# A change to a kernel

A Trainium2 kernel in Tile for eight cores. Each change is traced through the code before it is run; then its result is given, and at the end why.

## The inputs

From the reference program:

~~~python
D_MODEL = 1024
BATCH = 1
SEQ = 1024
DEPTH = 1
DEC_BATCH = 1
DEC_SEQ = 512
PAST_LEN = 128
MIX_WIDTH = D_MODEL
HY_WIDTH = MIX_WIDTH // 2
ML_WIDTH = MIX_WIDTH - HY_WIDTH
ML_HEADS = 4
ML_HEAD_DIM = ML_WIDTH // ML_HEADS
ML_CHUNK = 64
HY_ORDER = 2
HY_EMB = 33
HY_BANDS = (HY_EMB - 1) // 2
HY_FILTER_HIDDEN = 64
HY_DECAY_TARGET = 1e-2
HY_FAST_DECAY_PCT = 0.3
HY_SLOW_DECAY_PCT = 1.5
HY_MAX_DECAY = math.log(HY_DECAY_TARGET) / HY_FAST_DECAY_PCT
HY_MIN_DECAY = math.log(HY_DECAY_TARGET) / HY_SLOW_DECAY_PCT
D_FF = 2816
EPS = 1e-6
OFF_Q = 3 * HY_WIDTH
OFF_K = OFF_Q + ML_WIDTH
OFF_V = OFF_K + ML_WIDTH
OFF_O = OFF_V + ML_WIDTH
OFF_G = OFF_O + ML_WIDTH
N_GATE = 4 * ML_HEADS
P_IN = OFF_G + N_GATE
CONV_CH = OFF_V
kernel_name = "hyena_mlstm_parallel_encoder"
F32 = jnp.float32
_drawn_inputs = setup_float32
def setup_float32(seed: int = 0) -> dict:
    key = jax.random.key(0)
    ks = jax.random.split(key, 28)
    nrm = lambda k, shape, scale: jax.random.normal(k, shape, F32) * scale
    is_f = jnp.array([0.0, 1.0, 0.0, 1.0], F32)[None, :, None]
    gate_b = jnp.where(is_f > 0,
                       3.0 + 3.0 * jax.random.uniform(ks[5], (DEPTH, 4, ML_HEADS), F32),
                       0.1 * jax.random.normal(ks[6], (DEPTH, 4, ML_HEADS), F32)).reshape(DEPTH, N_GATE)
    return {
        "x_prompt": nrm(ks[0], (BATCH, SEQ, D_MODEL), 1.0),
        "x_sample": nrm(ks[1], (DEC_BATCH, DEC_SEQ, D_MODEL), 1.0),
        "norm1_g": 1.0 + nrm(ks[2], (DEPTH, D_MODEL), 0.02),
        "w_in": nrm(ks[3], (DEPTH, D_MODEL, P_IN), D_MODEL ** -0.5),
        "conv_w": nrm(ks[4], (DEPTH, 3, CONV_CH), 3 ** -0.5),
        "conv_b": nrm(ks[7], (DEPTH, CONV_CH), 0.02),
        "gate_b": gate_b,
        "filt_w1": nrm(ks[8], (DEPTH, HY_EMB, HY_FILTER_HIDDEN), HY_EMB ** -0.5),
        "filt_b1": nrm(ks[9], (DEPTH, HY_FILTER_HIDDEN), 0.1),
        "filt_freq1": 1.0 + nrm(ks[10], (DEPTH, HY_FILTER_HIDDEN), 0.1),
        "filt_w2": nrm(ks[11], (DEPTH, HY_FILTER_HIDDEN, HY_FILTER_HIDDEN), HY_FILTER_HIDDEN ** -0.5),
        "filt_b2": nrm(ks[12], (DEPTH, HY_FILTER_HIDDEN), 0.1),
        "filt_freq2": 1.0 + nrm(ks[13], (DEPTH, HY_FILTER_HIDDEN), 0.1),
        "filt_w3": nrm(ks[14], (DEPTH, HY_FILTER_HIDDEN, 2 * HY_ORDER * HY_WIDTH), HY_FILTER_HIDDEN ** -0.5),
        "hy_bias": nrm(ks[15], (DEPTH, HY_ORDER, HY_WIDTH), 0.1),
        "ml_norm_g": 1.0 + nrm(ks[16], (DEPTH, ML_WIDTH), 0.02),
        "w_out": nrm(ks[17], (DEPTH, MIX_WIDTH, D_MODEL), MIX_WIDTH ** -0.5),
        "norm2_g": 1.0 + nrm(ks[18], (DEPTH, D_MODEL), 0.02),
        "w_up": nrm(ks[19], (DEPTH, D_MODEL, 2 * D_FF), D_MODEL ** -0.5),
        "ffn_conv_w": nrm(ks[20], (DEPTH, 3, 2 * D_FF), 3 ** -0.5),
        "ffn_conv_b": nrm(ks[21], (DEPTH, 2 * D_FF), 0.02),
        "w_down": nrm(ks[22], (DEPTH, D_FF, D_MODEL), D_FF ** -0.5),
        "final_g": 1.0 + nrm(ks[23], (D_MODEL,), 0.02),
    }
def setup_float32(seed=0):
    import zlib
    import numpy as np
    out = dict(_drawn_inputs(seed))
    spreads = {}
    factors = {'ml_norm_g': 8.0, 'norm2_g': 4.641, 'ffn_conv_b': 4.463, 'final_g': 2.894}
    for name, (base, spread) in spreads.items():
        noise = np.random.default_rng([zlib.crc32(name.encode()), seed]).standard_normal(out[name].shape)
        drawn = base * np.exp(spread * noise) if base else spread * noise
        out[name] = __import__('jax').numpy.asarray(drawn.astype(out[name].dtype))
    for name, factor in factors.items():
        out[name] = (out[name] * factor).astype(out[name].dtype)
    return out
def setup_inputs():
    return {k: jnp.asarray(v).astype(jnp.bfloat16) for k, v in setup_float32(0).items()}
~~~

## The kernel

This version passes the check below. Parts that the changes do not touch are left out, as marked.

~~~python
import math
import ml_dtypes
import numpy as np
import concourse.bass as bass
import concourse.tile as tile
from concourse import mybir
BF = mybir.dt.bfloat16
F32 = mybir.dt.float32
AF = mybir.ActivationFunctionType
OP = mybir.AluOpType
NPBF = ml_dtypes.bfloat16
D = 1024
HY = 512
OFF_Q = 1536
OFF_K = 2048
OFF_V = 2560
OFF_O = 3072
OFF_G = 3584
DFF = 2816
EPS = 1e-6
SEQS = ((1024, 0, 1), (512, 1024, 1027))
XW = 1540
MAGIC = 12582912.0
GROUPS = [list(range(8))]
def input_shard_spec():
    return {
        "hy_bias": (None, None, ("core_a", "core_b", "hbm")),
        "ml_norm_g": (None, ("core_a", "core_b")),
    }
def _dft_tables():
    def make(L):
        H = L // 2
# ... lines 33 to 35 left out
        fec = np.cos(np.pi * k * (2 * n + 1) / L)
        fes = np.sin(np.pi * k * (2 * n + 1) / L)
        fes[:, 0] = alt
        foc = np.cos(np.pi * (2 * k + 1) * (2 * n + 1) / (2 * L))
        fos = np.sin(np.pi * (2 * k + 1) * (2 * n + 1) / (2 * L))
        kec = np.cos(2 * np.pi * k * n / L)
        kec[:, 0] *= 0.5
        kes = np.sin(2 * np.pi * k * n / L)
        kecn = kec[:, :256].copy()
        kecn[:, 0] = 0.5 * alt
        return dict(fec=fec, fes=fes, foc=foc, fos=fos, kec=kec, kes=kes, kecn=kecn,
                    iec=fec.T.copy(), ies=fes.T.copy())
# ... lines 48 to 50 left out
    return {k: np.ascontiguousarray(v).astype(NPBF) for k, v in t.items()}
def _zfeat():
    cols = []
    for L in (1024, 512):
        tt = np.linspace(0.0, 1.0, L)[:, None]
        fr = np.linspace(1e-4, 15, 16)
        ang = (2.0 * math.pi / L) * np.arange(L)[:, None] * fr[None]
        cols.append(np.concatenate([tt, np.cos(ang), -np.sin(ang)], -1).T)
    z = np.concatenate(cols, 1)
    hi = z.astype(NPBF)
    lo = (z - hi.astype(np.float64)).astype(NPBF)
    return np.concatenate([hi, lo], 0)
C_DEL, C_MASK, C_SEL, C_SELB, C_N = 0, 2, 258, 262, 774
def _percore():
    mx = math.log(1e-2) / 0.3
    mn = math.log(1e-2) / 1.5
# ... lines 67 to 94 left out
def kernel(tc, ins, outs):
    nc = tc.nc
    V, S, G, T, Y = nc.vector, nc.scalar, nc.gpsimd, nc.tensor, nc.sync
    pid = nc.partition_id()
# ... lines 99 to 105 left out
    conv_w, conv_b = ins["conv_w"][0], ins["conv_b"]
    gate_b = ins["gate_b"]
    tabs_np = _dft_tables()
    tabs_d = {k: nc.inline_tensor(v, name="tab_" + k) for k, v in tabs_np.items()}
    zf_d = nc.inline_tensor(_zfeat(), name="zfeat")
    pc_np, eb_np = _percore()
    pc_d = nc.inline_tensor(pc_np, name="percore")
    eb_d = nc.inline_tensor(eb_np, name="ebsel")
    id_d = nc.inline_tensor(np.eye(128).astype(NPBF), name="ident")
    alt = np.zeros((1, 256), NPBF)
    alt[0] = ((-1.0) ** np.arange(256)).astype(NPBF)
    alt[0, 0] = 0.5
    alt_d = nc.inline_tensor(alt, name="altrow")
    def colpart(ap, n):
        return ap.rearrange("(a p) n -> p a n", p=128) if n is None else ap
    from contextlib import ExitStack
    with ExitStack() as top:
        pool = lambda name, bufs=1, **kw: top.enter_context(tc.tile_pool(name=name, bufs=bufs, **kw))
        P0 = pool("persist")
        ident = P0.tile([128, 128], BF, name="ident_t")
        Y.dma_start(ident[:], id_d[:])
        cols = P0.tile([128, 40], F32, name="cols")
        pc = P0.tile([128, C_N], F32, name="pc")
        Y.dma_start(pc[:], pc_d[bass.ds(pid, 1)].rearrange("o p f -> (o p) f"))
        ebt = P0.tile([68, 196], BF, name="ebt")
        fcol = P0.tile([128, 4, 44], F32, name="fcol")
        ones = P0.tile([128, 128], BF, name="ones")
        V.memset(ones[:], 1.0)
        neghalf = P0.tile([128, 196], F32, name="neghalf")
        V.memset(neghalf[:], -0.5)
        pk_ml = P0.tile([128, 8, 100], BF, name="pk_ml")
        pk_hy = P0.tile([128, 8, 196], BF, name="pk_hy")
        rv_ml = P0.tile([128, 8, 100], BF, name="rv_ml")
        rv_hy = P0.tile([128, 8, 196], BF, name="rv_hy")
        def rsqrt_cols(out, ms):
            G.tensor_tensor(out, ms, neghalf[:ms.shape[0], :ms.shape[1]], OP.pow)
        with ExitStack() as mid, ExitStack() as late:
            mpool = lambda name, bufs=1, **kw: mid.enter_context(tc.tile_pool(name=name, bufs=bufs, **kw))
            ps = mpool("ps", space=bass.MemoryType.PSUM)
            psA = lambda shape, dt=F32: ps.tile(shape, dt, tag="A", bufs=3, name="psA")
            psT = lambda shape, dt=BF: ps.tile(shape, dt, tag="T", bufs=2, name="psT")
            psX = lambda shape, dt=F32: ps.tile(shape, dt, tag="X", bufs=3, name="psX")
            M = mpool("mix")
            FP = ExitStack()
            FL = FP.enter_context(tc.tile_pool(name="filt", bufs=1))
            inp = ExitStack()
            I = inp.enter_context(tc.tile_pool(name="inp", bufs=1, side="right"))
            rows = M.tile([40, 128], BF, name="rows")
            V.memset(rows[:], 0.0)
            p64 = pid * 64
            for o in range(2):
                Y.dma_start(rows[0:3, 64 * o:64 * o + 64], conv_w[:, bass.ds(p64 + HY * o, 64)])
                Y.dma_start(rows[3:4, 64 * o:64 * o + 64], conv_b[:, bass.ds(p64 + HY * o, 64)])
            Y.dma_start(rows[4:7, 0:64], conv_w[:, bass.ds(p64 + 2 * HY, 64)])
            Y.dma_start(rows[7:8, 0:64], conv_b[:, bass.ds(p64 + 2 * HY, 64)])
            h128 = head * 128
            Y.dma_start(rows[8:11, :], conv_w[:, bass.ds(h128 + OFF_Q, 128)])
            Y.dma_start(rows[11:12, :], conv_b[:, bass.ds(h128 + OFF_Q, 128)])
            Y.dma_start(rows[12:15, :], conv_w[:, bass.ds(h128 + OFF_K, 128)])
            Y.dma_start(rows[15:16, :], conv_b[:, bass.ds(h128 + OFF_K, 128)])
            Y.dma_start(rows[16:24, :], ins["norm1_g"].rearrange("o (a p) -> (o a) p", p=128))
            Y.dma_start(rows[24:32, :], ins["norm2_g"].rearrange("o (a p) -> (o a) p", p=128))
            for i, nm in enumerate(("filt_b1", "filt_freq1", "filt_b2", "filt_freq2")):
                for o in range(2):
                    G.dma_start(rows[32 + i:33 + i, 64 * o:64 * o + 64], ins[nm][:, :])
            Y.dma_start(rows[36:37, :].rearrange("o (a c) -> o a c", a=2), ins["hy_bias"][:, :, :])
            Y.dma_start(rows[37:38, :], ins["ml_norm_g"][:, :])
            for g, c in ((0, 64), (2, 68), (1, 96), (3, 100)):
                Y.dma_start(rows[38:39, c:c + 4], gate_b[:, 4 * g:4 * g + 4])
            pt = psT([128, 40])
            T.transpose(pt[:], rows[:], ident[:40, :40])
            V.tensor_copy(cols[:], pt[:])
            c1 = lambda i: cols[:, i:i + 1]
            zf = FL.tile([66, 1536], BF, name="zf")
            Y.dma_start(zf[:], zf_d[:])
            fw1 = FL.tile([66, 64], BF, name="fw1")
            for o in range(2):
                Y.dma_start(fw1[33 * o:33 * o + 33, :], ins["filt_w1"][0])
            fw2 = FL.tile([128, 128], BF, name="fw2")
            V.memset(fw2[:], 0.0)
            fw3 = FL.tile([128, 2, 2, 64], BF, name="fw3")
            w3 = ins["filt_w3"][0].rearrange("k (d o c) -> k d o c", d=2, o=2)
            for o in range(2):
                Y.dma_start(fw2[64 * o:64 * o + 64, 64 * o:64 * o + 64], ins["filt_w2"][0])
                for d in range(2):
                    Y.dma_start(fw3[64 * o:64 * o + 64, d], w3[:, d, :, bass.ds(p64, 64)])
            wA = I.tile([128, 8, 128], BF, name="wA")
            wB = I.tile([128, 8, 128], BF, name="wB")
            wQ = I.tile([128, 8, 128], BF, name="wQ")
            wK = I.tile([128, 8, 128], BF, name="wK")
            wV = I.tile([128, 8, 128], BF, name="wV")
            wO = I.tile([128, 8, 128], BF, name="wO")
            win = w_in.rearrange("(a p) n -> p a n", p=128)
            xt_tiles = []
            def load_x(i):
                t = I.tile([128, 1024], BF, tag="xin", bufs=3, name="xin")
                src = xp[128 * i:128 * i + 128, :] if i < 8 else xs_[128 * (i - 8):128 * (i - 8) + 128, :]
                Y.dma_start(t[:], src)
                return t
            V.memset(wB[:], 0.0)
            gts = I.tile([128, 8, 16], BF, name="gts")
            xt_tiles = [load_x(i) for i in range(2)]
            for o in range(2):
                Y.dma_start(wA[:, :, 64 * o:64 * o + 64], win[:, :, bass.ds(p64 + HY * o, 64)])
            Y.dma_start(wB[:, :, 0:64], win[:, :, bass.ds(p64 + 2 * HY, 64)])
            Y.dma_start(gts[:], win[:, :, OFF_G:OFF_G + 16])
            for wt, off in ((wK, OFF_K), (wV, OFF_V), (wQ, OFF_Q), (wO, OFF_O)):
                Y.dma_start(wt[:], win[:, :, bass.ds(h128 + off, 128)])
            for g, c in ((0, 64), (2, 68), (1, 96), (3, 100)):
                V.tensor_copy(wB[:, :, c:c + 4], gts[:, :, 4 * g:4 * g + 4])
            for wt in (wA, wB, wK, wV, wQ, wO):
                for k in range(8):
                    G.tensor_scalar(wt[:, k], wt[:, k], c1(16 + k), None, OP.mult)
            tab = {}
            for nm in ("kec", "kes", "kecn", "iec", "ies", "iec5", "ies5", "fec", "fes", "foc", "fos"):
                n, k = tabs_np[nm].shape
                tab[nm] = (FL if nm in ("kec", "kes", "kecn") else M).tile([128, n // 128, k], BF, name="t_" + nm)
            def load_tab(nm):
                Y.dma_start(tab[nm][:], tabs_d[nm].rearrange("(a p) k -> p a k", p=128))
            altrow = M.tile([1, 256], BF, name="altrow_t")
            Y.dma_start(altrow[:], alt_d[:])
            xT = I.tile([128, 8, XW], BF, name="xT")
            for c in (0, 1025, 1026, 1539):
                G.memset(xT[:, :, c:c + 1], 0.0)
            V1 = M.tile([128, 12, 129], BF, name="V1")
            G.memset(V1[:, :, 128:129], 1.0)
            def do_x(i, xt):
                sq = I.tile([128, 1024], BF, tag="sq", bufs=1, name="sq")
                ms = I.tile([128, 2], F32, tag="ms", bufs=4, name="ms")
                S.activation(sq[:], xt[:], AF.Square, scale=1.0 / 32.0, accum_out=ms[:, 0:1])
                V.tensor_scalar(ms[:, 0:1], ms[:, 0:1], EPS, None, OP.add)
                rsqrt_cols(ms[:, 1:2], ms[:, 0:1])
                xn = I.tile([128, 1024], BF, tag="xn", bufs=2, name="xn")
                V.tensor_scalar(xn[:], xt[:], ms[:, 1:2], None, OP.mult)
                tp = psT([128, 8, 128])
                for k in range(8):
                    T.transpose(tp[:, k], xn[:, 128 * k:128 * k + 128], ident[:])
                c = 1 + 128 * i if i < 8 else 1027 + 128 * (i - 8)
                V.tensor_copy(xT[:, 0:4, c:c + 128], tp[:, 0:4])
                S.copy(xT[:, 4:8, c:c + 128], tp[:, 4:8])
                pv = psA([128, 128])
                for k in range(8):
                    T.matmul(pv[:], xT[:, k, c:c + 128], wV[:, k], start=k == 0, stop=k == 7)
                S.copy(V1[:, i, 0:128], pv[:])
            it = FL.tile([128, 1024], F32, tag="it", name="it")
            G.iota(it[:], [[1, 1024]], base=0, channel_multiplier=0, allow_small_or_imprecise_dtypes=True)
            wind = FL.tile([128, 1536], BF, name="wind")
            S.activation(wind[:, 0:1024], it[:], AF.Exp, scale=pc[:, 0:1])
            S.activation(wind[:, 1024:1536], it[:, 0:512], AF.Exp, scale=pc[:, 1:2])
            fsc = M.tile([128, 4], F32, name="fsc")
            for l in range(2):
                V.tensor_scalar(fsc[:, 2 * l:2 * l + 1], c1(33 + 2 * l), 1.0 / (2 * math.pi), None, OP.mult)
                V.tensor_tensor(fsc[:, 2 * l + 1:2 * l + 2], fsc[:, 2 * l:2 * l + 1], c1(32 + 2 * l), OP.mult)
            hid = zf
            for l in range(2):
                u = FL.tile([128, 768], F32, tag="fu", name="fu")
                for a, n in ((0, 512), (512, 256)):
                    pu = psX([128, n])
                    if l == 0:
                        for o in range(2):
                            T.matmul(pu[64 * o:64 * o + 64], fw1[:], zf[:, 768 * o + a:768 * o + a + n], start=True, stop=True)
                    else:
                        T.matmul(pu[:], fw2[:], hid[:, a:a + n], start=True, stop=True)
                    V.tensor_scalar(u[:, a:a + n], pu[:], fsc[:, 2 * l:2 * l + 1], fsc[:, 2 * l + 1:2 * l + 2], OP.mult, OP.add)
                kk = FL.tile([128, 768], F32, name="fk", tag="fk", bufs=1)
                V.tensor_scalar(kk[:], u[:], MAGIC, MAGIC, OP.add, OP.subtract)
                V.tensor_tensor(u[:], u[:], kk[:], OP.subtract)
                hid = FL.tile([128, 768], BF, name="hid%d" % l)
                S.activation(hid[:], u[:], AF.Sin, scale=6.283185)
            hw = [FL.tile([128, 1536], BF, name="hw%d" % d) for d in range(2)]
            for d in range(2):
                for o, a, n in ((0, 0, 512), (0, 512, 256), (1, 0, 256), (1, 256, 512)):
                    ph = psX([128, n])
                    c = 768 * o + a
                    T.matmul(ph[:], fw3[64 * o:64 * o + 64, d].rearrange("k o c -> k (o c)"), hid[64 * o:64 * o + 64, a:a + n], start=True, stop=True)
                    V.tensor_tensor(hw[d][:, c:c + n], ph[:], wind[:, c:c + n], OP.mult)
            cwx = []
            KS = []
            for q, (L, t0, _) in enumerate(SEQS):
                H = L // 2
                NC = H // 128
                h0, h1 = hw[0][:, t0:t0 + L], hw[1][:, t0:t0 + L]
                G.memset(h1[:, 0:1], 0.0)
                ss = FL.tile([128, 4], F32, name="ss%d" % q)
                for d, hh in ((0, h0), (1, h1)):
                    sqd = FL.tile([128, 1024], BF, tag="sqd", bufs=1, name="sqd")
                    S.activation(sqd[:, :L], hh, AF.Square, accum_out=ss[:, d:d + 1])
                V.tensor_tensor(ss[:, 0:1], ss[:, 0:1], ss[:, 1:2], OP.add)
                rsqrt_cols(ss[:, 1:2], ss[:, 0:1])
                V.tensor_tensor(ss[:, 2:3], ss[:, 0:1], ss[:, 1:2], OP.mult)
                V.scalar_tensor_tensor(h0[:, 0:1], ss[:, 2:3], c1(36), h0[:, 0:1], OP.mult, OP.add)
                cw = M.tile([128, 4], F32, name="cwx%d" % q)
                V.tensor_scalar(cw[:], cols[:, 0:4], ss[:, 1:2], 1.0 / L, OP.mult, OP.mult)
                cwx.append(cw)
                sd = [FL.tile([128, 1024], BF, tag="sd%d" % i, bufs=1, name="sd") for i in range(2)]
                V.tensor_tensor(sd[0][:, :L], h0, h1, OP.add)
                V.tensor_tensor(sd[1][:, :L], h0, h1, OP.subtract)
                KT = []
                for src, op in ((0, OP.add), (0, OP.subtract), (1, OP.subtract), (1, OP.add)):
                    f = FL.tile([128, 512], BF, tag="kf", bufs=2, name="kf")
# ... lines 306 to 314 left out
                    kt = FL.tile([128, 4, 128], BF, tag="kt%d" % len(KT), name="kt")
                    S.copy(kt[:, :NC], tp[:])
                    KT.append(kt)
                tp = psT([1, 128])
                T.transpose(tp[:], sd[0][:, H:H + 1], ident[:])
                sH = FL.tile([1, 128], BF, tag="sH", name="sH")
                V.tensor_copy(sH[:], tp[:])
                KR = M.tile([128, 2, NC, 128], BF, name="KR%d" % q)
                KI = M.tile([128, 2, NC, 128], BF, name="KI%d" % q)
                KC = M.tile([128, 2, NC, 128], BF, name="KC%d" % q)
                KS.append((KR, KI, KC))
                st = 2 if q else 1
                kec = lambda n, k, nm: tab[nm][:, n, 128 * st * k:128 * st * (k + 1):st]
                if q == 0:
                    for nm in ("kec", "kes", "kecn", "iec", "ies"):
                        load_tab(nm)
                    koc, kos = tab["iec"], tab["ies"]
                else:
                    for nm in ("iec5", "ies5"):
                        load_tab(nm)
                    koc, kos = tab["iec5"], tab["ies5"]
                specs = (
                    (KT[0], lambda n, k: kec(n, k, "kec"), True),
                    (KT[2], lambda n, k: kec(n, k, "kes"), False),
                    (KT[1], lambda n, k: koc[:, n, 128 * k:128 * k + 128], False),
                    (KT[3], lambda n, k: kos[:, n, 128 * k:128 * k + 128], False),
                )
                for si, (kt, tf, extra) in enumerate(specs):
                    pk = psX([128, NC, 128])
                    for k in range(NC):
                        for n in range(NC):
                            T.matmul(pk[:, k], tf(n, k), kt[:, n], start=n == 0, stop=n == NC - 1 and not extra)
                        if extra:
                            T.matmul(pk[:, k], altrow[0:1, (0 if k == 0 else 128):(0 if k == 0 else 128) + 128], sH[:], start=False, stop=True)
# ... lines 349 to 364 left out
            uA = M.tile([128, XW], BF, name="uA")
            uB = M.tile([64, XW], BF, name="uB")
            uK = M.tile([128, XW], BF, name="uK")
            uQ = M.tile([128, 800], BF, name="uQ")
# ... lines 369 to 371 left out
            gI = M.tile([128, 1024], F32, name="gI")
            gF = M.tile([128, 1024], F32, tag="g2", name="gF")
            G.memset(gI[:], 0.0)
            G.memset(gF[:], 0.0)
            for g in range(3):
                for i in range(4 * g, 4 * g + 4):
                    xt = xt_tiles[i]
                    if i + 2 < 12:
                        xt_tiles.append(load_x(i + 2))
                    do_x(i, xt)
                c = 1 + 512 * g if g < 2 else 1027
                for wt, u in ((wB, uB), (wA, uA), (wK, uK)):
                    pa = psA([128, 512])
                    for k in range(8):
                        T.matmul(pa[:], wt[:, k], xT[:, k, c:c + 512], start=k == 0, stop=k == 7)
                    S.copy(u[:, c:c + 512], pa[:u.shape[0], :])
                    if wt is wB:
                        lo = 512 * (g % 2)
                        pb = 64 * (g // 2)
                        L = 512 if g == 2 else 1024
                        for dst, r0 in ((gI, 64), (gF, 96)):
                            b = cols[r0:r0 + 8, 38:39]
                            S.activation(dst[pb:pb + 8, lo:lo + 512], pa[r0:r0 + 8, :], AF.Identity, bias=b)
                            hi = L - lo
                            e = hi - 513
                            rev = dst[pb + 32:pb + 40, hi - 1:(e if e >= 0 else None):-1]
                            S.activation(rev, pa[r0:r0 + 8, :], AF.Identity, bias=b)
                if g == 0:
                    for nm in ("fec", "fes"):
                        load_tab(nm)
                if g == 1:
                    for nm in ("foc", "fos"):
                        load_tab(nm)
            xq = I.tile([128, 8, 800], BF, name="xq")
            def picked(base, lo, w, c0, c1_):
                v = base[..., lo:lo + 16 * w] if len(base.shape) == 2 else base[:, :, lo:lo + 16 * w]
                if len(base.shape) == 2:
                    return v.rearrange("p (b h c) -> p b h c", h=2, c=w)[:, :, bass.ds(half, 1), c0:c1_].squeeze(2)
                return v.rearrange("p k (b h c) -> p k b h c", h=2, c=w)[:, :, :, bass.ds(half, 1), c0:c1_].squeeze(3)
            xqp = xq[:, :, 0:528].rearrange("p k (b c) -> p k b c", c=66)
            xqs = xq[:, :, 528:800].rearrange("p k (b c) -> p k b c", c=34)
# ... lines 413 to 421 left out
            so = M.tile([128, 768], BF, name="so")
# ... lines 423 to 433 left out
            R = late.enter_context(tc.tile_pool(name="lateR", bufs=1, side="right", reuse_waits="tile"))
            wo_ml = R.tile([128, 4, 1024], BF, name="wo_ml")
            wo_hy = R.tile([128, 8, 1024], BF, name="wo_hy")
            xo_p = R.tile([128, 1024], BF, name="xo_p")
            xo_s = R.tile([68, 1024], BF, name="xo_s")
            fin_g = R.tile([128, 1024], BF, name="fin_g")
# ... lines 440 to 452 left out
            def load_wup(pool_, g):
                t = pool_.tile([128, 8, 2, 256], BF, name="wup%d" % g)
                for vg in range(2):
                    Y.dma_start(t[:, :, vg], wsrc[:, :, DFF * vg + 256 * g:DFF * vg + 256 * g + 256])
                wup.append(t)
            for g in range(1):
                load_wup(R, g)
            def conv(dst, u0, u1, u2, cw):
                V.tensor_scalar(dst, u1, cw[1], cw[3], OP.mult, OP.add)
                V.scalar_tensor_tensor(dst, u0, cw[0], dst, OP.mult, OP.add)
                V.scalar_tensor_tensor(dst, u2, cw[2], dst, OP.mult, OP.add)
            cl = lambda i, n=128: [cols[:n, i + j:i + j + 1] for j in range(4)]
            vc = M.tile([64, 1536], BF, name="vc")
            xc = M.tile([128, 1536], BF, name="xc")
            kT = M.tile([128, 1536], BF, name="kT")
            qT = M.tile([128, 768], BF, name="qT")
# ... lines 469 to 479 left out
            ga = M2.tile([128, 1024], F32, tag="g3", name="ga")
            gb = M2.tile([128, 1024], F32, name="gb")
# ... lines 482 to 485 left out
            zero = M.tile([128, 1], F32, name="zero")
# ... lines 487 to 492 left out
            mN = M.tile([128, 1024], F32, tag="g2", name="mN")
            bN = M2.tile([128, 1024], F32, name="bN")
            aN = None
            for dst, src, sc in ((mN, ga, -1.0), (bN, gb, -1.0), (None, gI, 1.0)):
                if dst is None:
                    aN = dst = M2.tile([128, 1024], F32, tag="g3", name="aN")
# ... lines 499 to 503 left out
            acol = M.tile([128, 12, 2], F32, name="acol")
# ... lines 505 to 509 left out
            bq = M2.tile([128, 768], F32, name="bq")
            mq = M2.tile([128, 768], F32, name="mq")
# ... lines 512 to 514 left out
            emc = M.tile([128, 6, 2], F32, name="emc")
# ... lines 516 to 520 left out
            NMD = M2.tile([128, 4, 768], F32, name="NMD")
            NM = [NMD[:, d] for d in range(2)]
            ND = [NMD[:, 2 + d] for d in range(2)]
# ... lines 524 to 531 left out
            def hyena(q):
                L, t0, _ = SEQS[q]
                H = L // 2
                NC = H // 128
                KR, KI, KC = KS[q]
# ... lines 537 to 544 left out
                F = W2.tile([128, 512], BF, tag="hyF", bufs=2, name="hyF")
# ... lines 546 to 551 left out
                fa = W2.tile([64, 2, 512], BF, tag="hyfa", bufs=1, name="hyfa")
                G.tensor_tensor(fa[:, 0, :H], x1[:, 0:H], rev(x1), OP.add)
                G.tensor_tensor(fa[:, 1, :H], x1[:, 0:H], rev(x1), OP.subtract)
                for o in range(2):
# ... lines 556 to 558 left out
                    pmt = W2.tile([128, 4, 128], BF, tag="pmt", name="pmt")
# ... lines 560 to 567 left out
                    xrb = W2.tile([128, 2, NC, 64], BF, tag="xrb", bufs=1, name="xrb")
                    xib = W2.tile([128, 2, NC, 64], BF, tag="xib", bufs=1, name="xib")
                    S.copy(xrb[:], xr[:])
                    V.tensor_copy(xib[:], xi[:])
                    tt = [W2.tile([128, 2, NC, 64], BF, tag="t%d" % i, bufs=1, name="tt") for i in range(4)]
# ... lines 573 to 583 left out
                    P_, M_ = pp[b0:b0 + 64, :H], pmm[b0:b0 + 64, :H]
# ... lines 585 to 592 left out
                    if o == 0:
                        zz = [W2.tile([64, 512], BF, tag="zz%d" % i, bufs=1, name="zz") for i in range(4)]
# ... lines 595 to 598 left out
                        F = W2.tile([128, 512], BF, tag="hyF", bufs=2, name="hyF")
                        V.tensor_tensor(F[0:64, :H], zz[0][:, :H], zz[1][:, :H], OP.add)
                        V.tensor_tensor(F[64:128, :H], zz[2][:, :H], zz[3][:, :H], OP.add)
                    else:
                        mb = W2.tile([128, 512], BF, tag="hymb", bufs=1, name="hymb")
                        S.copy(mb[64:128, :H], M_)
                        sa = W2.tile([128, 2, 512], BF, tag="hysa", bufs=1, name="hysa")
# ... lines 606 to 619 left out
            Pm = M2.tile([128, 2, 8, 512], BF, name="Pm")
            Ps = M2.tile([128, 2, 4, 256], BF, name="Ps")
            for q, (L, t0, _) in enumerate(SEQS):
                NB = L // 128
                TQ = L // 2
                PP = Ps if q else Pm
                qo = 512 * q
                for j in range(NB):
# ... lines 628 to 630 left out
                    E = W2.tile([128, 2, 512], F32, tag="E", bufs=2, name="E")
# ... lines 632 to 643 left out
                for k in range(NB // 2):
# ... lines 645 to 650 left out
                    dn = W2.tile([128, 8], F32, tag="dn", name="dn")
# ... lines 652 to 654 left out
                    hm = W2.tile([128, 128], F32, tag="hm", name="hm")
                    S.activation(hm[:], pv[:, 0, 0:128], AF.Copy, scale=dn[:, 2:3])
                    V.scalar_tensor_tensor(hm[:], pv[:, 1, 0:128], dn[:, 3:4], hm[:], OP.mult, OP.add)
                    sqm = W2.tile([128, 128], BF, tag="sqm", name="sqm")
# ... lines 659 to 661 left out
                    ym = W2.tile([128, 128], BF, tag="ym", name="ym")
# ... lines 663 to 675 left out
            frow = M.tile([44, 4, 128], BF, name="frow")
# ... lines 677 to 689 left out
            lpool = lambda name, bufs=1, **kw: late.enter_context(tc.tile_pool(name=name, bufs=bufs, **kw))
            Fp = lpool("ffn", reuse_waits="tile")
            F2 = lpool("ffn2", bufs=2)
            ps2 = lpool("ps2", space=bass.MemoryType.PSUM)
            WU = ExitStack()
            WP = WU.enter_context(tc.tile_pool(name="wup", bufs=1, reuse_waits="tile"))
            for g in range(1, 11):
                load_wup(WP, g)
            wdn = Fp.tile([128, 22, 1024], BF, name="wdn")
# ... lines 699 to 701 left out
            ya = Fp.tile([128, 4, 196], BF, name="ya")
# ... lines 703 to 707 left out
            x2 = Fp.tile([128, 8, 196], BF, name="x2")
            x2g = Fp.tile([128, 8, 196], BF, name="x2g")
            h2 = Fp.tile([128, 8, 196], BF, name="h2")
            sq2 = Fp.tile([128, 8, 196], BF, name="sq2")
            r2 = Fp.tile([128, 196], F32, name="r2")
            r2b = Fp.tile([128, 196], BF, name="r2b")
            py = [ps2.tile([128, 2, 256], F32, tag="py", bufs=4, name="py") for i in range(4)]
            for c in range(8):
                o = py[c // 2][:, c % 2, 0:196]
                dc = slice(128 * c, 128 * c + 128)
                T.matmul(o, xo_s[:, dc], ebt[:], start=True, stop=False)
                T.matmul(o[:, 1:129], xo_p[:, dc], ident[:], start=False, stop=False)
                for R in range(8):
                    T.matmul(o, wo_hy[64:128, R, dc], rv_hy[64:128, R, :], start=False, stop=False)
                for h in range(4):
                    T.matmul(o, wo_ml[:, h, dc], ya[:, h, :], start=False, stop=h == 3)
            pss = ps2.tile([128, 196], F32, name="pss")
            for c in range(8):
# ... lines 726 to 728 left out
                T.matmul(pss[:], ones[:], sq2[:, c], start=c == 0, stop=c == 7)
                S.activation(x2g[:, c], o, AF.Copy, scale=cols[:, 24 + c:25 + c])
            V.tensor_scalar(r2[:], pss[:], EPS, None, OP.add)
            rsqrt_cols(r2b[:], r2[:])
            for c in range(8):
                V.tensor_tensor(h2[:, c], x2g[:, c], r2b[:], OP.mult)
            act = Fp.tile([128, 22, 194], BF, name="act")
            for j in range(22):
                g, jj = j // 2, j % 2
                pu = ps2.tile([128, 2, 196], F32, tag="pu", bufs=3, name="pu")
                acc = F2.tile([128, 2, 194], F32, tag="acc", name="acc")
# ... lines 740 to 748 left out
                sg = F2.tile([128, 194], F32, tag="sg", name="sg")
# ... lines 750 to 752 left out
            EP = lpool("every", reuse_waits="tile")
            sets = ((0, 128, 1), (130, 64, 131))
            po = [[ps2.tile([128, 512], F32, tag="py", bufs=4, name="po") for _ in range(2)] for _ in sets]
# ... lines 756 to 759 left out
            fo = [EP.tile([128, 1024], BF, name="fo%d" % si) for si in range(2)]
            every = [EP.tile([128, 8, 1024], BF, name="every%d" % si) for si in range(2)]
            for si, (a, m, xa) in enumerate(sets):
                fs = Fp.tile([128, 4], F32, name="fs%d" % si)
# ... lines 764 to 766 left out
                for nh in range(2):
                    sf = F2.tile([128, 512], BF, tag="sf", name="sf")
# ... lines 769 to 779 left out
~~~

## The check

Each version is built for the chip and then run in the instruction-level simulator with its race detector on. The run must end, and the outputs must be finite and agree with the reference within bounds. A version can fail by a data race, a semaphore race, a deadlock, NaN or inf, wrong values, a read of memory that it has not written, or a refusal by the build. The simulator fills memory that was never written with NaN and refuses most reads of bytes that still belong to an earlier tile. Tile gives a tile its slot at its first write; tiles of one tag take their slots in the order in which the code first writes them, while other ready work may be reordered; a deadlock over slots is found when the kernel is built.

## Change 1, to the kernel above

~~~diff
--- before.py
+++ after.py
@@ -116,8 +116,6 @@
     alt[0] = ((-1.0) ** np.arange(256)).astype(NPBF)
     alt[0, 0] = 0.5
     alt_d = nc.inline_tensor(alt, name="altrow")
-    def colpart(ap, n):
-        return ap.rearrange("(a p) n -> p a n", p=128) if n is None else ap
     from contextlib import ExitStack
     with ExitStack() as top:
         pool = lambda name, bufs=1, **kw: top.enter_context(tc.tile_pool(name=name, bufs=bufs, **kw))
@@ -125,13 +123,14 @@
         ident = P0.tile([128, 128], BF, name="ident_t")
         Y.dma_start(ident[:], id_d[:])
         cols = P0.tile([128, 40], F32, name="cols")
+        fcl = P0.tile([128, 12], F32, name="fcl")
         pc = P0.tile([128, C_N], F32, name="pc")
-        Y.dma_start(pc[:], pc_d[bass.ds(pid, 1)].rearrange("o p f -> (o p) f"))
+        G.dma_start(pc[:], pc_d[bass.ds(pid, 1)].rearrange("o p f -> (o p) f"))
         ebt = P0.tile([68, 196], BF, name="ebt")
         fcol = P0.tile([128, 4, 44], F32, name="fcol")
         ones = P0.tile([128, 128], BF, name="ones")
         V.memset(ones[:], 1.0)
-        neghalf = P0.tile([128, 196], F32, name="neghalf")
+        neghalf = P0.tile([128, 1], F32, name="neghalf")
         V.memset(neghalf[:], -0.5)
         pk_ml = P0.tile([128, 8, 100], BF, name="pk_ml")
         pk_hy = P0.tile([128, 8, 196], BF, name="pk_hy")
@@ -150,45 +149,46 @@
             FL = FP.enter_context(tc.tile_pool(name="filt", bufs=1))
             inp = ExitStack()
             I = inp.enter_context(tc.tile_pool(name="inp", bufs=1, side="right"))
-            rows = M.tile([40, 128], BF, name="rows")
-            V.memset(rows[:], 0.0)
             p64 = pid * 64
-            for o in range(2):
-                Y.dma_start(rows[0:3, 64 * o:64 * o + 64], conv_w[:, bass.ds(p64 + HY * o, 64)])
-                Y.dma_start(rows[3:4, 64 * o:64 * o + 64], conv_b[:, bass.ds(p64 + HY * o, 64)])
-            Y.dma_start(rows[4:7, 0:64], conv_w[:, bass.ds(p64 + 2 * HY, 64)])
-            Y.dma_start(rows[7:8, 0:64], conv_b[:, bass.ds(p64 + 2 * HY, 64)])
             h128 = head * 128
-            Y.dma_start(rows[8:11, :], conv_w[:, bass.ds(h128 + OFF_Q, 128)])
-            Y.dma_start(rows[11:12, :], conv_b[:, bass.ds(h128 + OFF_Q, 128)])
-            Y.dma_start(rows[12:15, :], conv_w[:, bass.ds(h128 + OFF_K, 128)])
-            Y.dma_start(rows[15:16, :], conv_b[:, bass.ds(h128 + OFF_K, 128)])
-            Y.dma_start(rows[16:24, :], ins["norm1_g"].rearrange("o (a p) -> (o a) p", p=128))
-            Y.dma_start(rows[24:32, :], ins["norm2_g"].rearrange("o (a p) -> (o a) p", p=128))
-            for i, nm in enumerate(("filt_b1", "filt_freq1", "filt_b2", "filt_freq2")):
-                for o in range(2):
-                    G.dma_start(rows[32 + i:33 + i, 64 * o:64 * o + 64], ins[nm][:, :])
-            Y.dma_start(rows[36:37, :].rearrange("o (a c) -> o a c", a=2), ins["hy_bias"][:, :, :])
-            Y.dma_start(rows[37:38, :], ins["ml_norm_g"][:, :])
-            for g, c in ((0, 64), (2, 68), (1, 96), (3, 100)):
-                Y.dma_start(rows[38:39, c:c + 4], gate_b[:, 4 * g:4 * g + 4])
-            pt = psT([128, 40])
-            T.transpose(pt[:], rows[:], ident[:40, :40])
-            V.tensor_copy(cols[:], pt[:])
-            c1 = lambda i: cols[:, i:i + 1]
             zf = FL.tile([66, 1536], BF, name="zf")
             Y.dma_start(zf[:], zf_d[:])
             fw1 = FL.tile([66, 64], BF, name="fw1")
+            rows1 = M.tile([12, 128], BF, name="rows1")
             for o in range(2):
-                Y.dma_start(fw1[33 * o:33 * o + 33, :], ins["filt_w1"][0])
+                S.dma_start(fw1[33 * o:33 * o + 33, :], ins["filt_w1"][0])
+            for i, nm in enumerate(("filt_b1", "filt_freq1", "filt_b2", "filt_freq2")):
+                S.dma_start(rows1[8 + i:9 + i, :].rearrange("o (a c) -> o a c", a=2), ins[nm][:, :].unsqueeze(1).to_broadcast([1, 2, 64]))
+            S.dma_start(rows1[0:8, :], ins["norm1_g"].rearrange("o (a p) -> (o a) p", p=128))
             fw2 = FL.tile([128, 128], BF, name="fw2")
             V.memset(fw2[:], 0.0)
             fw3 = FL.tile([128, 2, 2, 64], BF, name="fw3")
             w3 = ins["filt_w3"][0].rearrange("k (d o c) -> k d o c", d=2, o=2)
             for o in range(2):
-                Y.dma_start(fw2[64 * o:64 * o + 64, 64 * o:64 * o + 64], ins["filt_w2"][0])
-                for d in range(2):
-                    Y.dma_start(fw3[64 * o:64 * o + 64, d], w3[:, d, :, bass.ds(p64, 64)])
+                S.dma_start(fw2[64 * o:64 * o + 64, 64 * o:64 * o + 64], ins["filt_w2"][0])
+            for d in range(2):
+                for o in range(2):
+                    G.dma_start(fw3[64 * o:64 * o + 64, d], w3[:, d, :, bass.ds(p64, 64)])
+            rows = M.tile([40, 128], BF, name="rows")
+            V.memset(rows[:], 0.0)
+            o2 = lambda a: a.rearrange("t (o c) -> t o c", o=2)
+            G.dma_start(o2(rows[0:3, :]), o2(conv_w[:, 0:2 * HY])[:, :, bass.ds(p64, 64)])
+            G.dma_start(o2(rows[3:4, :]), o2(conv_b[:, 0:2 * HY])[:, :, bass.ds(p64, 64)])
+            G.dma_start(rows[36:37, :].rearrange("o (a c) -> o a c", a=2), ins["hy_bias"][:, :, :])
+            for g, c in ((0, 64), (1, 96)):
+                G.dma_start(o2(rows[38:39, c:c + 8]), gate_b.rearrange("o (u g c) -> o u g c", u=2, g=2)[:, :, g, :])
+            G.dma_start(rows[4:7, 0:64], conv_w[:, bass.ds(p64 + 2 * HY, 64)])
+            G.dma_start(rows[7:8, 0:64], conv_b[:, bass.ds(p64 + 2 * HY, 64)])
+            G.dma_start(rows[8:11, :], conv_w[:, bass.ds(h128 + OFF_Q, 128)])
+            G.dma_start(rows[11:12, :], conv_b[:, bass.ds(h128 + OFF_Q, 128)])
+            G.dma_start(rows[12:15, :], conv_w[:, bass.ds(h128 + OFF_K, 128)])
+            G.dma_start(rows[15:16, :], conv_b[:, bass.ds(h128 + OFF_K, 128)])
+            G.dma_start(rows[24:32, :], ins["norm2_g"].rearrange("o (a p) -> (o a) p", p=128))
+            G.dma_start(rows[37:38, :], ins["ml_norm_g"][:, :])
+            pt = psT([128, 12])
+            T.transpose(pt[:], rows1[:], ident[:12, :12])
+            V.tensor_copy(fcl[:], pt[:])
+            c1 = lambda i: cols[:, i:i + 1]
             wA = I.tile([128, 8, 128], BF, name="wA")
             wB = I.tile([128, 8, 128], BF, name="wB")
             wQ = I.tile([128, 8, 128], BF, name="wQ")
@@ -198,24 +198,26 @@
             win = w_in.rearrange("(a p) n -> p a n", p=128)
             xt_tiles = []
             def load_x(i):
-                t = I.tile([128, 1024], BF, tag="xin", bufs=3, name="xin")
+                t = I.tile([128, 1024], BF, tag="xin", bufs=8, name="xin")
                 src = xp[128 * i:128 * i + 128, :] if i < 8 else xs_[128 * (i - 8):128 * (i - 8) + 128, :]
                 Y.dma_start(t[:], src)
-                return t
+                xt_tiles.append(t)
             V.memset(wB[:], 0.0)
             gts = I.tile([128, 8, 16], BF, name="gts")
-            xt_tiles = [load_x(i) for i in range(2)]
+            def scale_w(wt):
+                V.tensor_tensor(wt[:], wt[:], fcl[:, 0:8].unsqueeze(2).to_broadcast([128, 8, 128]), OP.mult)
+            load_x(0)
+            load_x(1)
+            Y.dma_start(wV[:], win[:, :, bass.ds(h128 + OFF_V, 128)])
+            load_x(2)
+            load_x(3)
+            Y.dma_start(wB[:, :, 0:64], win[:, :, bass.ds(p64 + 2 * HY, 64)])
+            Y.dma_start(gts[:], win[:, :, OFF_G:OFF_G + 16])
             for o in range(2):
                 Y.dma_start(wA[:, :, 64 * o:64 * o + 64], win[:, :, bass.ds(p64 + HY * o, 64)])
-            Y.dma_start(wB[:, :, 0:64], win[:, :, bass.ds(p64 + 2 * HY, 64)])
-            Y.dma_start(gts[:], win[:, :, OFF_G:OFF_G + 16])
-            for wt, off in ((wK, OFF_K), (wV, OFF_V), (wQ, OFF_Q), (wO, OFF_O)):
-                Y.dma_start(wt[:], win[:, :, bass.ds(h128 + off, 128)])
-            for g, c in ((0, 64), (2, 68), (1, 96), (3, 100)):
-                V.tensor_copy(wB[:, :, c:c + 4], gts[:, :, 4 * g:4 * g + 4])
-            for wt in (wA, wB, wK, wV, wQ, wO):
-                for k in range(8):
-                    G.tensor_scalar(wt[:, k], wt[:, k], c1(16 + k), None, OP.mult)
+            Y.dma_start(wK[:], win[:, :, bass.ds(h128 + OFF_K, 128)])
+            for i in range(4, 8):
+                load_x(i)
             tab = {}
             for nm in ("kec", "kes", "kecn", "iec", "ies", "iec5", "ies5", "fec", "fes", "foc", "fos"):
                 n, k = tabs_np[nm].shape
@@ -224,19 +226,31 @@
                 Y.dma_start(tab[nm][:], tabs_d[nm].rearrange("(a p) k -> p a k", p=128))
             altrow = M.tile([1, 256], BF, name="altrow_t")
             Y.dma_start(altrow[:], alt_d[:])
+            for nm in ("kec", "kes", "kecn", "iec", "ies"):
+                load_tab(nm)
+            for i in range(8, 12):
+                load_x(i)
+            for nm in ("iec5", "ies5"):
+                load_tab(nm)
+            for wt, off in ((wQ, OFF_Q), (wO, OFF_O)):
+                Y.dma_start(wt[:], win[:, :, bass.ds(h128 + off, 128)])
+            for nm in ("fec", "fes", "foc", "fos"):
+                load_tab(nm)
             xT = I.tile([128, 8, XW], BF, name="xT")
             for c in (0, 1025, 1026, 1539):
                 G.memset(xT[:, :, c:c + 1], 0.0)
             V1 = M.tile([128, 12, 129], BF, name="V1")
             G.memset(V1[:, :, 128:129], 1.0)
-            def do_x(i, xt):
+            def x_norm(i):
+                xt = xt_tiles[i]
                 sq = I.tile([128, 1024], BF, tag="sq", bufs=1, name="sq")
                 ms = I.tile([128, 2], F32, tag="ms", bufs=4, name="ms")
                 S.activation(sq[:], xt[:], AF.Square, scale=1.0 / 32.0, accum_out=ms[:, 0:1])
                 V.tensor_scalar(ms[:, 0:1], ms[:, 0:1], EPS, None, OP.add)
                 rsqrt_cols(ms[:, 1:2], ms[:, 0:1])
-                xn = I.tile([128, 1024], BF, tag="xn", bufs=2, name="xn")
-                V.tensor_scalar(xn[:], xt[:], ms[:, 1:2], None, OP.mult)
+                V.tensor_scalar(xt[:], xt[:], ms[:, 1:2], None, OP.mult)
+            def x_proj(i):
+                xn = xt_tiles[i]
                 tp = psT([128, 8, 128])
                 for k in range(8):
                     T.transpose(tp[:, k], xn[:, 128 * k:128 * k + 128], ident[:])
@@ -254,10 +268,9 @@
             S.activation(wind[:, 1024:1536], it[:, 0:512], AF.Exp, scale=pc[:, 1:2])
             fsc = M.tile([128, 4], F32, name="fsc")
             for l in range(2):
-                V.tensor_scalar(fsc[:, 2 * l:2 * l + 1], c1(33 + 2 * l), 1.0 / (2 * math.pi), None, OP.mult)
-                V.tensor_tensor(fsc[:, 2 * l + 1:2 * l + 2], fsc[:, 2 * l:2 * l + 1], c1(32 + 2 * l), OP.mult)
-            hid = zf
-            for l in range(2):
+                V.tensor_scalar(fsc[:, 2 * l:2 * l + 1], fcl[:, 9 + 2 * l:10 + 2 * l], 1.0 / (2 * math.pi), None, OP.mult)
+                V.tensor_tensor(fsc[:, 2 * l + 1:2 * l + 2], fsc[:, 2 * l:2 * l + 1], fcl[:, 8 + 2 * l:9 + 2 * l], OP.mult)
+            def layer(l, hid):
                 u = FL.tile([128, 768], F32, tag="fu", name="fu")
                 for a, n in ((0, 512), (512, 256)):
                     pu = psX([128, n])
@@ -272,16 +285,19 @@
                 V.tensor_tensor(u[:], u[:], kk[:], OP.subtract)
                 hid = FL.tile([128, 768], BF, name="hid%d" % l)
                 S.activation(hid[:], u[:], AF.Sin, scale=6.283185)
+                return hid
             hw = [FL.tile([128, 1536], BF, name="hw%d" % d) for d in range(2)]
-            for d in range(2):
-                for o, a, n in ((0, 0, 512), (0, 512, 256), (1, 0, 256), (1, 256, 512)):
-                    ph = psX([128, n])
-                    c = 768 * o + a
-                    T.matmul(ph[:], fw3[64 * o:64 * o + 64, d].rearrange("k o c -> k (o c)"), hid[64 * o:64 * o + 64, a:a + n], start=True, stop=True)
-                    V.tensor_tensor(hw[d][:, c:c + n], ph[:], wind[:, c:c + n], OP.mult)
+            def layer3(hid):
+                for d in range(2):
+                    for o, a, n in ((0, 0, 512), (0, 512, 256), (1, 0, 256), (1, 256, 512)):
+                        ph = psX([128, n])
+                        c = 768 * o + a
+                        T.matmul(ph[:], fw3[64 * o:64 * o + 64, d].rearrange("k o c -> k (o c)"), hid[64 * o:64 * o + 64, a:a + n], start=True, stop=True)
+                        V.tensor_tensor(hw[d][:, c:c + n], ph[:], wind[:, c:c + n], OP.mult)
             cwx = []
             KS = []
-            for q, (L, t0, _) in enumerate(SEQS):
+            def spectrum(q):
+                L, t0, _ = SEQS[q]
                 H = L // 2
                 NC = H // 128
                 h0, h1 = hw[0][:, t0:t0 + L], hw[1][:, t0:t0 + L]
@@ -325,14 +341,7 @@
                 KS.append((KR, KI, KC))
                 st = 2 if q else 1
                 kec = lambda n, k, nm: tab[nm][:, n, 128 * st * k:128 * st * (k + 1):st]
-                if q == 0:
-                    for nm in ("kec", "kes", "kecn", "iec", "ies"):
-                        load_tab(nm)
-                    koc, kos = tab["iec"], tab["ies"]
-                else:
-                    for nm in ("iec5", "ies5"):
-                        load_tab(nm)
-                    koc, kos = tab["iec5"], tab["ies5"]
+                koc, kos = (tab["iec5"], tab["ies5"]) if q else (tab["iec"], tab["ies"])
                 specs = (
                     (KT[0], lambda n, k: kec(n, k, "kec"), True),
                     (KT[2], lambda n, k: kec(n, k, "kes"), False),
@@ -373,12 +382,29 @@
             gF = M.tile([128, 1024], F32, tag="g2", name="gF")
             G.memset(gI[:], 0.0)
             G.memset(gF[:], 0.0)
+            hid = layer(0, zf)
+            x_norm(0)
+            x_norm(1)
+            hid = layer(1, hid)
+            scale_w(wV)
+            for g, c in ((0, 64), (2, 68), (1, 96), (3, 100)):
+                V.tensor_copy(wB[:, :, c:c + 4], gts[:, :, 4 * g:4 * g + 4])
+            x_norm(2)
+            x_proj(0)
+            layer3(hid)
+            x_norm(3)
+            x_proj(1)
+            for wt in (wB, wA, wK):
+                scale_w(wt)
+            pt = psT([128, 40])
+            T.transpose(pt[:], rows[:], ident[:40, :40])
+            V.tensor_copy(cols[:], pt[:])
             for g in range(3):
                 for i in range(4 * g, 4 * g + 4):
-                    xt = xt_tiles[i]
-                    if i + 2 < 12:
-                        xt_tiles.append(load_x(i + 2))
-                    do_x(i, xt)
+                    if i + 2 < 12 and i >= 2:
+                        x_norm(i + 2)
+                    if i >= 2:
+                        x_proj(i)
                 c = 1 + 512 * g if g < 2 else 1027
                 for wt, u in ((wB, uB), (wA, uA), (wK, uK)):
                     pa = psA([128, 512])
@@ -396,12 +422,10 @@
                             e = hi - 513
                             rev = dst[pb + 32:pb + 40, hi - 1:(e if e >= 0 else None):-1]
                             S.activation(rev, pa[r0:r0 + 8, :], AF.Identity, bias=b)
-                if g == 0:
-                    for nm in ("fec", "fes"):
-                        load_tab(nm)
-                if g == 1:
-                    for nm in ("foc", "fos"):
-                        load_tab(nm)
+                if g < 2:
+                    spectrum(g)
+            scale_w(wQ)
+            scale_w(wO)
             xq = I.tile([128, 8, 800], BF, name="xq")
             def picked(base, lo, w, c0, c1_):
                 v = base[..., lo:lo + 16 * w] if len(base.shape) == 2 else base[:, :, lo:lo + 16 * w]
@@ -729,7 +753,8 @@
                 T.matmul(pss[:], ones[:], sq2[:, c], start=c == 0, stop=c == 7)
                 S.activation(x2g[:, c], o, AF.Copy, scale=cols[:, 24 + c:25 + c])
             V.tensor_scalar(r2[:], pss[:], EPS, None, OP.add)
-            rsqrt_cols(r2b[:], r2[:])
+            S.activation(r2[:], r2[:], AF.Sqrt)
+            V.reciprocal(r2b[:], r2[:])
             for c in range(8):
                 V.tensor_tensor(h2[:, c], x2g[:, c], r2b[:], OP.mult)
             act = Fp.tile([128, 22, 194], BF, name="act")
~~~

### Trace

1. The hunks in order.
 - `colpart` is removed.
 - `fcl` [128,12] F32 is added; `pc` is loaded from the GpSimd queue; `neghalf` shrinks from [128,196] to [128,1].
 - `rows` loses rows 16-23 (norm1_g) and 32-35 (filter vectors). These go into a new `rows1` [12,128], transposed into `fcl`. The other row loads move to GpSimd, some merged.
 - `xin` goes from 3 to 8 buffers; loads are reordered; `scale_w` on VectorE replaces the GpSimd scaling loop; table loads move up.
 - `do_x` splits into `x_norm` (in place) and `x_proj`; tag `xn` goes.
 - `layer`, `layer3` and `spectrum` become functions, called later; `cols` is filled later.
 - The FFN rsqrt becomes ScalarE `Sqrt` plus VectorE `reciprocal`.

2. `neghalf`. `rsqrt_cols` slices `neghalf[:ms.shape[0], :ms.shape[1]]`. The printed callers left are `ms[:, 0:1]` and `ss[:, 0:1]`, both one column. The only printed 196-wide caller, `rsqrt_cols(r2b[:], r2[:])`, is replaced. Calls in lines 659-661 and 769-779 are left out; nothing is guessed about them.

3. `rows1`. Rows 0-7 come from norm1_g; rows 8+i from b1, freq1, b2, freq2. All twelve rows are written over 128 columns: the vectors fill [1,2,64] from `[1,64].unsqueeze(1).to_broadcast([1, 2, 64])`. A DMA source may repeat. So `fcl[:, 0:8]` is norm1_g; 8 and 10 are biases, 9 and 11 frequencies. `fsc` reads `9 + 2 * l` as frequency and `8 + 2 * l` as bias: l=0 gives 9, 8; l=1 gives 11, 10. These match the old columns 33, 32 and 35, 34. The transpose gives 12 bf16 per partition, an even, contiguous run, so each element lands at its own address under the paired-word rule in the Trainium skill's PSUM page.

4. `rows`. Does any later reader want a row now left zero? Rows 16-23 and 32-35 keep the memset zeros. Printed readers of `cols` use 0:4, 36, 38 and 24+c; `cl(i)` calls lie in omitted lines but are conv groups. No printed reader of 16-23 or 32-35 survives.

5. Merged loads. `o2(conv_w[:, 0:2 * HY])` is [3,2,512], sliced by `bass.ds(p64, 64)` to [3,2,64]; element (t,o,c) is channel 512*o + p64 + c, as the old loop had. The gate row: `gate_b` splits with u=2, g=2, c=4, offset 8u+4g+c. For g=0 the blocks are 0 and 2, placed at 64 and 68; for g=1, blocks 1 and 3, at 96 and 100. Same as the old list. Everything is bf16, so no cast arises, and plain copies are allowed from SP, ACT and GpSimd alike. `V.memset(rows[:], 0.0)` precedes the loads in code, and Tile records the overlap as a dependency.

6. `cols` moved. Its write is now `V.tensor_copy(cols[:], pt[:])` just before the g loop. First readers: gate bias `cols[r0:r0 + 8, 38:39]` inside the loop, then `c1(36)` and `cols[:, 0:4]` in `spectrum`. The code before it (`layer`, `layer3`, `scale_w`, `fsc`) reads `fcl`, `fsc`, `wind`, `fw3`. No read precedes the write.

7. Weight scaling. `fcl[:, 0:8].unsqueeze(2).to_broadcast([128, 8, 128])` pairs column k with slice k, equal to the old `c1(16 + k)`. Both inputs are in SBUF from partition 0, so the two-quadrant hang rule is not met. `wV` is scaled before `x_proj(0)`. `wB` gets its gate copies from `gts` first, then `scale_w(wB)` covers all 128 columns, gates included, once. `wA` and `wK` follow before the loop; `wQ`, `wO` after it, ahead of the omitted projections. No weight is scaled twice.

8. x tiles. `load_x` appends in the order 0,1,2,3,4..7,8..11, so `xt_tiles[i]` is tile i. Before the loop: norm 0,1,2; proj 0; norm 3; proj 1. In the loop, i=0,1 do nothing; i=2 gives norm 4, proj 2; i=3 norm 5, proj 3; i=9 norm 11, proj 9; i=10,11 proj only. Every tile gets one norm before one proj. Block g=0 uses columns 1..512, filled by tiles 0-3. In place, `Square` reads xt before the multiply overwrites it, and the multiply reads and writes identical addresses, not a shifted overlap.

9. Slots of `xin`. With 8 buffers, load 8 waits for the release of tile 0, whose last reader is the transposes of `x_proj(0)`. Can that need a Y transfer behind load 8? `x_proj(0)` needs tile 0, `ident`, `wV` and `fcl`; all transfers are ahead of load 8 or on the ACT queue. Tile 3's release (load 11) needs `x_proj(3)`. On the way lie `layer`, `layer3`, `wB`, `wA`, `wK` and `cols`, from earlier Y loads or GpSimd loads. Behind load 8 sit `iec5`, `ies5`, `wQ`, `wO`, `fec`..`fos`, first needed by `spectrum(1)` or later. `spectrum(0)` needs kec, kes, kecn, iec, ies, all ahead of load 8. There is no cycle.

10. PSUM tags. The banks remain A 3, T 2, X 3. T order is now fcl, proj 0, proj 1, cols, proj 2..., each read by a copy soon after. X goes to layer 0, layer 1, layer3, then `spectrum`; each `psX` tile is consumed before a third successor. Interleaving x work between these users adds no use that holds two T slots while awaiting a third in the printed lines.

11. `spectrum` as function. Its body keeps indentation; `h0`, `h1`, `KT`, `kec`, `koc` are local, and the lambdas run inside the call. `KS` and `cwx` are appended in order 0, 1. `hw` is complete, from `layer3`, before the first call. `layer(l, hid)` takes `zf` then hid0 and returns the new tile. `FL` must still be open at the calls; the line closing `FP` is not printed, so nothing is concluded from it.

12. Space. `xin` adds 10240 bytes, `xn` gives back 4096, `neghalf` about 768; `rows1` and `fcl` add about 320. Printed tiles with 32-byte rounding, taking the L=1024 tables as 512x512 (`kecn` 512x256) and the L=512 pair as 256x256: P0 14464, M 72672, FL 49344, I 68544, total 205024. Against about 208 KiB, about 7,800 bytes remain. Omitted lines may hold more, so the full total cannot be formed; the printed part fits.

13. FFN rsqrt. `r2` is F32 [128,196] with EPS added; `Sqrt` runs in place on SBUF, then `V.reciprocal(r2b[:], r2[:])` writes bf16. That is the pairing the Trainium skill's ScalarE page recommends instead of `Rsqrt`; the shipped sqrt fit measured 58 ULP, far below bf16 rounding. It is elementwise, so no low-precision accumulation occurs. `r2b` is then read by the unchanged multiply.

14. Forecast. No fault stands on the printed lines. The riskiest access is load 8 into tile 0's slot, closed by `x_proj(0)` depending only on transfers ahead of it. Remaining doubt lies in unseen lines: where `FP` closes, hidden widths passed to `rsqrt_cols`, and hidden space. A pass is expected.

Verdict before the run: it passes the check (chance of passing: 82 in 100).

### Result

The version was refused by the build.

~~~text
ValueError: Not accumulating in float32! This might be a precision bug. Fix or silence `with nc.allow_low_precision(reason=...):`
~~~

## Trying a fix

The message is the build's precision guard and is printed without a line number or tile name, so the line has to be found by elimination. The change adds one kind of compute call that the passing version does not show: `V.reciprocal(r2b[:], r2[:])`. Its output `r2b` is BF, while its input `r2` is F32. The `pow` that it replaces also wrote `r2b`, through `G.tensor_tensor`, and was accepted; so were the BF outputs of `tensor_scalar` and `tensor_tensor`. The guard therefore likely tests the output dtype of `reciprocal` itself, although that instruction sums nothing, which step 13 took as sufficient. The repair can give `reciprocal` an F32 output and round afterwards. `r2` is F32 and is dead after this use, so it can hold the result, and a copy fills `r2b`. No other printed line calls `reciprocal`.

~~~diff
--- before.py
+++ after.py
@@ -755,5 +755,6 @@
             V.tensor_scalar(r2[:], pss[:], EPS, None, OP.add)
             S.activation(r2[:], r2[:], AF.Sqrt)
-            V.reciprocal(r2b[:], r2[:])
+            V.reciprocal(r2[:], r2[:])
+            V.tensor_copy(r2b[:], r2[:])
             for c in range(8):
                 V.tensor_tensor(h2[:, c], x2g[:, c], r2b[:], OP.mult)
~~~

The reciprocal then reads and writes F32 at identical addresses, and `tensor_copy` makes the one rounding to BF that `h2` read before. No tile or byte is added, and `Sqrt` stays in place of `pow`. The first fault arose while the code was being traced, so slot allocation, deadlock, space and race checks of the moved loads have not yet run. The place where `FP` closes remains unseen. These doubts outweigh any from the patch, yet a pass is more likely. Chance of passing: 80 in 100.

The patched version passed the check.

The pass confirms that the reciprocal's bf16 output was the fault and that the slot, space and race checks accept the moved loads; the patched version was not run on a chip. The patch cures the fault for the check: `reciprocal` now writes F32 and `tensor_copy` rounds. It adds one VectorE instruction on 196 columns and gives up no part of the change. That no other printed line calls `reciprocal` holds; left-out lines remain unseen.

## Why change 1 failed

The deciding rule comes from the message and from the pass of the patch, since the message names no instruction: the builder's low-precision check wants a float32 output from a reciprocal, although it sums nothing along the free dimension, unless `nc.allow_low_precision` surrounds it. Before the change the same bf16 tile was written by `rsqrt_cols(r2b[:], r2[:])`, a `G.tensor_tensor` with `OP.pow`, which the builder accepted. The repair gives the check the float32 output that it asks for, without `nc.allow_low_precision`. It does not make the result more precise: VectorE computes in fp32, and either form rounds the reciprocal to bf16 once before `h2` is formed, so the patch only satisfies the check.

On a chip. The build refuses this version, so no program exists and nothing reaches a chip.

The trace in hindsight. Step 13 is wrong. It saw "`V.reciprocal(r2b[:], r2[:])` writes bf16" and closed with "It is elementwise, so no low-precision accumulation occurs", assuming that the builder's check covers only real sums. A new VectorE operation with a bf16 output was the place at risk; that the check covers it is shown by the message together with the pass of the patch. The step's citation of the ScalarE page covers the choice of functions, not the output dtype; that page puts the reciprocal first and the `Sqrt` after it, while the kernel takes them the other way round.

Step 9 is slightly off in saying that what lies on the way to `x_proj(3)` comes from earlier Y loads or GpSimd loads: `fw1`, `fw2` and `rows1` come through `S.dma_start`, which is not behind load 8 either, so its conclusion holds, and the patched version built without a deadlock. Step 14 is wrong in saying that no fault stands on the printed lines and in expecting a pass: it placed the remaining doubt in unseen lines, while the fault stood in a printed one.

To carry over. When a change replaces an accepted instruction by `V.reciprocal`, check the declared dtype of its output tile: the builder's low-precision check refuses a bf16 output there, elementwise or not, unless `nc.allow_low_precision` is given.
